# A change to a kernel

A Trainium2 kernel in Tile. Each change is traced through the code before it is run; then its result is given, and at the end why.

## The inputs

From the reference program:

~~~python
D_MODEL = 1024
BATCH = 1
SEQ = 128
DEPTH = 1
DEC_BATCH = 1
DEC_SEQ = 2048
PAST_LEN = 128
GRID_W = 64
N_MIXERS = 2
HGRN_EXPAND = 128
HGRN_HEADS = D_MODEL // HGRN_EXPAND
HGRN_DK = HGRN_EXPAND
HGRN_DV = D_MODEL // HGRN_HEADS
CHUNK = 32
N_HGRN = (DEPTH + N_MIXERS - 1) // N_MIXERS
N_CONV = DEPTH // N_MIXERS
CONV_W = 3
D_FF = 2816
N_MOD = 6
EPS = 1e-6
kernel_name = "hybrid_hgrn2_shortconv_dit_step"
_drawn_inputs = setup_inputs
def setup_inputs(seed: int = 0) -> dict:
    key = jax.random.key(seed)
    ks = jax.random.split(key, 22)
    hk = HGRN_HEADS * HGRN_DK
    hv = HGRN_HEADS * HGRN_DV
    def nrm(k, shape, scale):
        return jax.random.normal(k, shape, jnp.float32) * scale
    return {
        "x_prompt": nrm(ks[0], (BATCH, SEQ, D_MODEL), 1.0),
        "x_sample": nrm(ks[1], (DEC_BATCH, DEC_SEQ, D_MODEL), 1.0),
        "state_hgrn": nrm(ks[2], (DEC_BATCH, N_HGRN, 2, HGRN_HEADS, HGRN_DK, HGRN_DV), 0.5),
        "c": nrm(ks[3], (DEC_BATCH, D_MODEL), 1.0),
        "c_ctx": nrm(ks[4], (D_MODEL,), 1.0),
        "ada_w": nrm(ks[5], (DEPTH, D_MODEL, N_MOD * D_MODEL), 0.5 * D_MODEL ** -0.5),
        "ada_b": nrm(ks[6], (DEPTH, N_MOD * D_MODEL), 0.02),
        "norm_mix_w": 1.0 + nrm(ks[7], (DEPTH, D_MODEL), 0.05),
        "norm_ffn_w": 1.0 + nrm(ks[8], (DEPTH, D_MODEL), 0.05),
        "hgrn_w_in": nrm(ks[9], (N_HGRN, D_MODEL, 3 * hk + 2 * hv), D_MODEL ** -0.5),
        "hgrn_lower_bounds": nrm(ks[10], (2, N_HGRN + 1, hk), 0.1),
        "hgrn_gnorm_w": 1.0 + nrm(ks[11], (N_HGRN, HGRN_DV), 0.05),
        "hgrn_w_out": nrm(ks[12], (N_HGRN, hv, D_MODEL), hv ** -0.5),
        "sconv_w_in": nrm(ks[13], (N_CONV, D_MODEL, 3 * D_MODEL), D_MODEL ** -0.5),
        "sconv_conv_w": nrm(ks[14], (N_CONV, CONV_W, D_MODEL), CONV_W ** -0.5),
        "sconv_conv_b": nrm(ks[15], (N_CONV, D_MODEL), 0.01),
        "sconv_w_out": nrm(ks[16], (N_CONV, D_MODEL, D_MODEL), D_MODEL ** -0.5),
        "ffn_w_up": nrm(ks[17], (DEPTH, D_MODEL, 2 * D_FF), D_MODEL ** -0.5),
        "ffn_conv_w": nrm(ks[18], (DEPTH, CONV_W, D_FF), CONV_W ** -0.5),
        "ffn_conv_b": nrm(ks[19], (DEPTH, D_FF), 0.01),
        "ffn_w_down": nrm(ks[20], (DEPTH, D_FF, D_MODEL), D_FF ** -0.5),
        "final_norm_w": 1.0 + nrm(ks[21], (D_MODEL,), 0.05),
    }
def setup_inputs(seed=0):
    import zlib
    import numpy as np
    out = dict(_drawn_inputs(seed))
    spreads = {}
    factors = {'state_hgrn': 8.0, 'norm_ffn_w': 4.145, 'hgrn_gnorm_w': 5.545, 'ffn_conv_b': 26.512}
    for name, (base, spread) in spreads.items():
        noise = np.random.default_rng([zlib.crc32(name.encode()), seed]).standard_normal(out[name].shape)
        drawn = base * np.exp(spread * noise) if base else spread * noise
        out[name] = __import__('jax').numpy.asarray(drawn.astype(out[name].dtype))
    for name, factor in factors.items():
        out[name] = (out[name] * factor).astype(out[name].dtype)
    return out
~~~

## The kernel

This version passes the check below. Parts that the changes do not touch are left out, as marked.

~~~python
from contextlib import ExitStack
import concourse.bass as bass
import concourse.tile as tile
from concourse import mybir
from concourse.masks import make_identity
from concourse._compat import with_exitstack
F32 = mybir.dt.float32
F16 = mybir.dt.float16
U32 = mybir.dt.uint32
AF = mybir.ActivationFunctionType
ALU = mybir.AluOpType
PSUM = bass.MemoryType.PSUM
DRAM = bass.MemoryType.DRAM
P = 128
D = 1024
KT = D // P
HEADS = 8
NLAT = 2048
NCTX = 128
NTOK = NLAT + NCTX
NCB = 22
ROW = 64
# ... lines 23 to 25 left out
PIECES = [(0, 512), (512, 512), (1024, 512), (1536, 512), (2048, 128)]
CTX = 4
PV_ADAB = 0
PV_NM = 48
PV_NF = 56
PV_FW = 64
# ... lines 32 to 36 left out
PV_N = 209
# ... lines 38 to 53 left out
):
    nc = tc.nc
    V = nc.vector
    A = nc.scalar
    T = nc.tensor
    G = nc.gpsimd
    sb = ctx.enter_context(tc.tile_pool(name="sb", bufs=1))
    ps = ctx.enter_context(tc.tile_pool(name="ps", bufs=4, space=PSUM))
    dr = ctx.enter_context(tc.tile_pool(name="dr", bufs=1, space=DRAM))
    uid = [0]
    def tl(shape, dt, tag, bufs=1):
        uid[0] += 1
        return sb.tile(shape, dt, tag=tag, name=f"{tag}_{uid[0]}", bufs=bufs)
    def pt(shape, tag, dt=F32):
# ... lines 68 to 84 stand in the diff
    V.tensor_copy(I16, I32)
    ones = tl([P, P], F32, "ones")
    G.memset(ones, 1.0)
    mh = tl([P, 4], F32, "mh")
    G.memset(mh, -0.5)
    m32 = tl([P, 512], F32, "m32")
    G.memset(m32, 0.0)
    G.memset(m32.rearrange("p (b c) -> p b c", c=32)[:, :, 0:1], 1.0)
    mk = tl([P, 2, 64], F32, "mk")
    G.memset(mk, 1.0)
    for hf in range(2):
        sl = slice(64 * hf, 64 * hf + 64)
        G.affine_select(out=mk[sl, 0], in_=mk[sl, 0], compare_op=ALU.is_ge, fill=0.0,
                        base=0, pattern=[[1, 64]], channel_multiplier=-1)
        G.affine_select(out=mk[sl, 1], in_=mk[sl, 1], compare_op=ALU.is_ge, fill=0.0,
                        base=0, pattern=[[-1, 64]], channel_multiplier=1)
# ... lines 101 to 103 left out
    pv = tl([P, PV_N], F32, "pv")
    nc.sync.dma_start(pv, pvec)
    cst = tl([P, 2, KT], F32, "cst")
    lbx = tl([P, 2, 2, 8], F32, "lbx")
    lbv = pv[:, PV_LB : PV_LB + 32].rearrange("p (d i h) -> p d i h", d=2, i=2)
    lbm = tl([P, 2, 8], F32, "lbm")
    V.tensor_tensor(lbm, lbv[:, :, 0], lbv[:, :, 1], ALU.max)
    for i in range(2):
        V.tensor_tensor(lbx[:, :, i], lbv[:, :, i], lbm, ALU.subtract)
    A.activation(lbx, lbx, AF.Exp)
    V.tensor_tensor(lbm, lbx[:, :, 0], lbx[:, :, 1], ALU.add)
    V.reciprocal(lbm, lbm)
# ... lines 116 to 125 stand in the diff
    cws = tl([P, 66], F32, "cws")
    V.tensor_scalar_mul(cws, pv[:, PV_CW : PV_CW + 66], IWS)
    mod = tl([P, 48, 2], F32, "mod")
    def ada_add(j0, j1, acc):
        V.tensor_tensor(
            mod[:, j0:j1], acc,
            pv[:, PV_ADAB + j0 : PV_ADAB + j1].unsqueeze(2).to_broadcast([P, j1 - j0, 2]),
            ALU.add)
    def ada_first(chunk):
        pr = [pt([2, 512], "pj") for _ in range(2)]
        for k in range(KT):
            raw = rt([P, D], F32, "wp")
            nc.sync.dma_start(raw, ada01[chunk, k])
            for i in range(2):
                T.matmul(pr[i], cst[:, :, k], raw[:, i * 512 : (i + 1) * 512],
                         start=(k == 0), stop=(k == KT - 1))
        row = rt([2, D], F32, "wr")
        for i in range(2):
            A.activation(row[:, i * 512 : (i + 1) * 512], pr[i], AF.Copy)
        pc = pt([P, KT, 2], "sc")
        for k in range(KT):
            T.transpose(pc[:, k], row[:, k * P : (k + 1) * P], I32[:2, :2])
        ada_add(8 * chunk, 8 * chunk + 8, pc)
    def ada_one(j):
        raw = rt([P, D], F32, "wr")
        nc.sync.dma_start(raw, adaT[(j - 16) * P : (j - 15) * P, :])
        for s in range(2):
            junk = rt([P, D], F16, "og")
            V.scalar_tensor_tensor(junk, raw, 1.0, cs[s], ALU.mult, ALU.mult,
                                   accum_out=mod[:, j, s : s + 1])
    wmod = tl([P, 2, 8, 2], F32, "wmod")
    def norm_scale(i, col, chunk):
# ... lines 158 to 174 stand in the diff
        pr = pt([1, 512], "pj")
        for k in range(KT):
            sq = rt([P, 512], F32, tags[k % len(tags)])
            A.activation(sq[:, :n], xs[k][:, :n], AF.Square)
            T.matmul(pr[:, :n], ones[:, 0:1], sq[:, :n], start=(k == 0), stop=(k == KT - 1))
        row = rt([1, 512], F32, "og")
        A.activation(row[:, :n], pr[:, :n], AF.Copy)
        pss = pt([P, 4], "sc")
        for j in range(nb):
            T.matmul(pss[:, j : j + 1], row[:, j * P : (j + 1) * P], ones[0:1, 0:1],
                     start=True, stop=True)
        return pss
    def sumsq(xs, n, tags, eng):
        nb = n // P
        acc = rt([P, 512], F32, tags[2])
        A.activation(acc[:, :n], xs[0][:, :n], AF.Square)
        for k in range(1, KT):
            sq = rt([P, 512], F32, tags[k % 2])
            A.activation(sq[:, :n], xs[k][:, :n], AF.Square)
            eng.tensor_tensor(acc[:, :n], acc[:, :n], sq[:, :n], ALU.add)
        pss = pt([P, 4], "sc")
        for j in range(nb):
            T.matmul(pss[:, j : j + 1], acc[:, j * P : (j + 1) * P], ones[:, 0:1],
                     start=True, stop=True)
        return pss
    def modulated(xs, bc, n, i, chunk, s, alloc, ttag):
        hs = []
# ... lines 202 to 211 left out
    def load_w(src, dsthi, dstlo, scale=WS):
# ... lines 213 to 215 left out
        if isinstance(scale, float):
            A.activation(dsthi, r3, AF.Copy, scale=scale)
        else:
            A.activation(dsthi, r3, AF.Identity, scale=scale)
        V.scalar_tensor_tensor(dstlo, r3, scale, dsthi, ALU.mult, ALU.subtract)
    def mm3(out, whl, hhl, n, first, last):
        T.matmul(out, whl[0], hhl[:, 0, :n], start=first, stop=False)
        T.matmul(out, whl[0], hhl[:, 1, :n], start=False, stop=False)
        T.matmul(out, whl[1], hhl[:, 0, :n], start=False, stop=last)
    H = {}
    XS = {}
    def load_x(p):
        t0, n = PIECES[p]
# ... lines 229 to 267 stand in the diff
        return t.rearrange("p (b h c) -> p b h c", h=2, c=64)
    def qtr(t):
        return t.rearrange("p (b h g c) -> p b h g c", h=2, g=2, c=32)
    PC = {}
    spill = {}
    WT = {}
    def head_weights(hd):
        wq = []
        for i in range(3):
            w = rt([P, 2, KT, P], F16, "wp")
            load_w(w_in[hd, i], w[:, 0], w[:, 1])
            wq.append(w)
        wvg = [rt([P, KT, 2 * P], F16, "wp") for _ in range(2)]
        for i in range(2):
# ... lines 282 to 288 stand in the diff
        small = n != 512
        wq, wvg = WT[hd]
        st = PC.setdefault((hd, p), {})
        for i in ((0, 1), (2,))[part]:
            pj = pt([P, 512], "pj")
            for k in range(KT):
                mm3(pj[:, :n], (wq[i][:, 0, k], wq[i][:, 1, k]), hp[k], n, k == 0, k == KT - 1)
# ... lines 296 to 305 stand in the diff
        sg = tl([P, n], F32, "sgc", 2) if small else rt([P, 512], F32, "sg")
        for j0 in range(0, nb, 2):
            m = min(2, nb - j0)
            pj = pt([P, 2, 2, P], "pj")
            for jj in range(m):
                tok = slice((j0 + jj) * P, (j0 + jj + 1) * P)
                o = pj[:, :, jj, :]
                for k in range(KT):
                    T.matmul(o, hp[k][:, 0, tok], wvg[0][:, k], start=(k == 0), stop=False)
                    T.matmul(o, hp[k][:, 0, tok], wvg[1][:, k], start=False, stop=False)
                    T.matmul(o, hp[k][:, 1, tok], wvg[0][:, k], start=False, stop=(k == KT - 1))
            A.activation(vt[:, j0 * P : (j0 + m) * P].rearrange("p (b c) -> p b c", c=P),
                         pj[:, 0, :m], AF.Copy, scale=IWS)
            A.activation(sg[:, j0 * P : (j0 + m) * P].rearrange("p (b c) -> p b c", c=P),
# ... lines 320 to 344 stand in the diff
        D32 = W5[:, :, :, :, last]
        rD = tl([P, 2, 2, 2, 1], F32, "rD", 2)
        Dh = tl([P, 2, 2, 1], F32, "Dh", 2)
# ... lines 348 to 375 stand in the diff
        st = PC[hd, p]
        c = slice(u * nt, (u + 1) * nt)
        if u == 0:
            if p != CTX:
                st["op"] = rt([P, 512], F32, "op")
# ... lines 381 to 411 stand in the diff
                    cc_ = slice(j * P + 64 * hf, j * P + 64 * hf + 64)
# ... lines 413 to 466 stand in the diff
        n = nb * P
# ... lines 468 to 481 stand in the diff
                                   ALU.mult, ALU.mult)
        o16 = rt([P, 2, 512], F16, "o16")
        A.activation(o16[:, 0, :n], og[:, :n], AF.Copy)
        V.tensor_tensor(o16[:, 1, :n], og[:, :n], o16[:, 0, :n], ALU.subtract)
        st["o16"] = o16
    def turn(hd, p):
        nb = PIECES[p][1] // P
        n = nb * P
        o16 = PC[hd, p]["o16"]
        pT = pt([P, 2, 512], "sc", F16)
        for i in range(2):
            for j in range(nb):
                c = slice(j * P, (j + 1) * P)
                T.transpose(pT[:, i, c], o16[:, i, c], I16)
        oT = rt([P, 2, 512], F16, "oT")
        A.activation(oT[:, :, :n], pT[:, :, :n], AF.Copy)
        sp = dr.tile([P, 2, n], F16, tag=f"sp{hd}_{p}", name=f"sp{hd}_{p}")
        nc.sync.dma_start(sp, oT[:, :, :n])
        spill[hd, p] = sp
    def back(hd, p):
        st = PC[hd, p]
        if p == CTX - 1:
            SB = rt([P, 4, P], F32, "SB")
            nc.sync.dma_start(SB[:, 3], state[1, hd])
            st["SB"] = SB
        SB, op, kvb, qb, D128 = st["SB"], st["op"], st["kvb"], st["qb"], st["D128b"]
        if p > 0:
            SBn = rt([P, 4, P], F32, "SB")
            PC[hd, p - 1]["SB"] = SBn
        for j in range(3, -1, -1):
            dst = SB[:, j - 1] if j > 0 else (SBn[:, 3] if p > 0 else None)
# ... lines 513 to 568 stand in the diff
    for i, chunk in enumerate((2, 5)):
        V.tensor_scalar_mul(g64[:, i], mod[:, 8 * chunk : 8 * chunk + 8], IWS)
    wo = []
    for m in range(KT):
        w = rt([P, 2, KT, P], F16, "wp")
        load_w(w_out[m], w[:, 0], w[:, 1], gw64)
        wo.append(w)
    X = {}
# ... lines 577 to 593 stand in the diff
        t0, n = PIECES[p]
        X[p] = []
        for m in range(KT):
            x = tl([P, 512], F32, "H", 32) if n == 512 else tl([P, n], F32, "Hc", 8)
            nc.sync.dma_start(x, xT[m * P : (m + 1) * P, t0 : t0 + n])
            X[p].append(x)
    def project(p, heads, ms=range(KT)):
        n = PIECES[p][1]
        s = int(p == CTX)
        for m in ms:
            pj = pt([P, 512], "pj")
            for k in heads:
                mm3(pj[:, :n], (wo[m][:, 0, k], wo[m][:, 1, k]), OG[p, k], n,
                    k == heads[0], k == heads[-1])
            x = X[p][m]
# ... lines 609 to 664 stand in the diff
        cbias = pv[:, PV_CB + cb : PV_CB + cb + 1]
        pa = pt([P, 512], "pj")
        pg = pt([P, 512], "pj")
        for pp, w in ((pa, wa), (pg, wg)):
            for k in range(KT):
# ... lines 670 to 676 stand in the diff
                               ALU.mult, ALU.add)
        V.scalar_tensor_tensor(y3[:, :, : row - 1], a3[:, :, 1:], w2, y3[:, :, : row - 1],
                               ALU.mult, ALU.add)
        A.activation(y[:, :n], y[:, :n], AF.Silu)
        V.scalar_tensor_tensor(y[:, :n], pg[:, :n], IWS, y[:, :n], ALU.mult, ALU.mult)
        u = rt([P, 2, 512], F16, utag)
# ... lines 683 to 688 stand in the diff
            wa = rt([P, 2, KT, P], F16, "wp")
            load_w(w_up[cb, 0], wa[:, 0], wa[:, 1])
            wg = rt([P, 2, KT, P], F16, "wp")
            load_w(w_up[cb, 1], wg[:, 0], wg[:, 1])
            ws.append((wa, wg))
        wd = []
        for cb in (c2, c2 + 1):
# ... lines 696 to 714 stand in the diff
    from concourse.bass_utils import run_bass_kernel_spmd as run
    g = {k: np.asarray(v) for k, v in inputs.items()}
    f = np.ascontiguousarray
    def cols(a):
        return a.reshape(-1, P).T
    xT = f(np.concatenate([g["x_sample"][0], g["x_prompt"][0]], axis=0).T)
    ada01 = f(g["ada_w"][0][:, : 2 * D].reshape(KT, P, 2, D).transpose(2, 0, 1, 3))
    adaT = f(g["ada_w"][0][:, 2 * D :].T)
    cc = f(np.concatenate([g["c"], g["c_ctx"][None]], axis=0))
# ... lines 724 to 733 left out
    state = f(g["state_hgrn"][0, 0])
# ... lines 735 to 738 left out
    args = {k: nc.dram_tensor(k, a.shape, mybir.dt.from_np(a.dtype), kind="ExternalInput").ap()
            for k, a in arrays.items()}
    for k, shape in outs.items():
        args[k] = nc.dram_tensor(k, shape, F32, kind="ExternalOutput").ap()
# ... lines 743 to 747 left out
~~~

## The check

Each version is built for the chip and then run in the instruction-level simulator with its race detector on. The run must end, and the outputs must be finite and agree with the reference within bounds. A version can fail by a data race, a semaphore race, a deadlock, NaN or inf, wrong values, a read of memory that it has not written, or a refusal by the build. The simulator fills memory that was never written with NaN and refuses most reads of bytes that still belong to an earlier tile. Tile gives a tile its slot at its first write; tiles of one tag take their slots in the order in which the code first writes them, while other ready work may be reordered; a deadlock over slots is found when the kernel is built. The race detector takes semaphore waits and drains, with what follows from them, as order. Queue order serves between TensorE's matmuls and transposes, except in the row-tile case below; on another engine it does not order a compute instruction's write after an earlier compute instruction's read, whatever the distance. It also counts as data races, when nothing orders them, two engines on one PSUM bank and 32-partition quadrant, reads included; two matmuls from different row tiles of one tiling mode into one bank and quadrant; and two Pool instructions in which different Q7 cores both read or both write the same 16 partitions, the cores being counted from each operand's start partition. A wait on an engine's compute instruction covers its earlier compute instructions. Most reads of SBUF or PSUM bytes last written under another tensor's name are refused, padding included.

## Change 1, to the kernel above

~~~diff
--- before.py
+++ after.py
@@ -68,17 +68,29 @@
         uid[0] += 1
         return ps.tile(shape, dt, tag=tag, name=f"{tag}_{uid[0]}", bufs=4)
     BUFS = {
-        "q": 2, "f": 4, "v": 2, "k": 1, "W": 1, "V": 1, "qh": 1, "kh": 1, "ks": 1, "kT": 1,
+        "q": 2, "f": 2, "v": 2, "k": 1, "W": 1, "V": 1, "qh": 1, "kh": 1, "kT": 1,
         "SB": 2, "og": 1, "o16": 1, "oT": 1,
         "op": 5, "qb": 4, "kvb": 4, "sg": 5,
-        "qi": 2, "qx": 1, "kx": 1, "Am": 2, "SF": 3,
+        "q3": 2, "k3": 1, "qx": 1, "Am": 2, "SF": 3,
         "wp": 8, "wr": 2,
     }
     def rt(shape, dt, tag):
         return tl(shape, dt, tag, BUFS[tag])
-    EV = ["q", "q", "f", "f", "f", "f", "v", "v"]
-    OD = ["k", "W", "V", "qh", "kh", "ks", "kT", "op"]
     LV = ["op", "qb", "kvb", "sg"]
+    def eight(group, shape, dt):
+        if group == "lv":
+            return lambda k: rt(shape, dt, LV[k % 4])
+        tags = {"even": ["q", "q", "v", "v", "f", None, "f", None],
+                "odd": ["k", "W", "V", "qh", "kh", "kT", "k3", "op"]}[group]
+        pair = []
+        def get(k):
+            if tags[k] is None:
+                return pair[-1][:, 1]
+            if tags[k] == "f":
+                pair.append(rt([P, 2] + shape[1:], dt, "f"))
+                return pair[-1][:, 0]
+            return rt(shape, dt, tags[k])
+        return get
     I32 = tl([P, P], F32, "I32")
     make_identity(nc, I32)
     I16 = tl([P, P], F16, "I16")
@@ -116,10 +128,8 @@
     V.tensor_tensor(lbm, lbm, lbx[:, :, 0], ALU.mult)
     c0 = tl([P, 2, 8], F32, "c0")
     c1 = tl([P, 2, 8], F32, "c1")
-    c1n = tl([P, 2, 8], F32, "c1n")
     V.tensor_scalar(c0, lbm, 0.5, 0.5, ALU.mult, ALU.add)
     V.tensor_scalar(c1, lbm, -0.5, 0.5, ALU.mult, ALU.add)
-    V.tensor_scalar(c1n, lbm, 0.5, -0.5, ALU.mult, ALU.add)
     A.activation(cst, pv[:, PV_C : PV_C + 16].rearrange("p (s k) -> p s k", s=2), AF.Silu)
     gw64 = tl([P, 1], F32, "gw64")
     V.tensor_scalar_mul(gw64, pv[:, PV_GN : PV_GN + 1], WS)
@@ -158,17 +168,18 @@
         V.scalar_tensor_tensor(
             wmod[:, i], mod[:, 8 * chunk : 8 * chunk + 8], 1.0,
             pv[:, col : col + 8].unsqueeze(2).to_broadcast([P, 8, 2]), ALU.add, ALU.mult)
-    def rstd_bc(pss, n):
+    def rstd_bc(pss, n, tag):
         nb = n // P
         r = tl([P, 4], F32, "rs", 2)
         V.tensor_scalar(r[:, :nb], pss[:, :nb], 1.0 / D, EPS, ALU.mult, ALU.add)
         r2 = tl([P, 4], F32, "rs2", 2)
         G.tensor_tensor(r2[:, :nb], r[:, :nb], mh[:, :nb], ALU.pow)
+        dg = rt([P, 4, P], F32, tag)
+        V.tensor_tensor(dg[:, :nb], I32.unsqueeze(1).to_broadcast([P, nb, P]),
+                        r2[:, :nb].unsqueeze(2).to_broadcast([P, nb, P]), ALU.mult)
         bc = pt([P, 512], "sc")
         for j in range(nb):
-            dg = tl([P, P], F32, "dg", 1)
-            V.tensor_scalar_mul(dg, I32, r2[:, j : j + 1])
-            T.matmul(bc[:, j * P : (j + 1) * P], ones, dg, start=True, stop=True)
+            T.matmul(bc[:, j * P : (j + 1) * P], ones, dg[:, j], start=True, stop=True)
         return bc
     def sumsq_pe(xs, n, tags):
         nb = n // P
@@ -229,39 +240,23 @@
         XS[p] = []
         if p == CTX:
             xc = rt([P, KT, n], F32, "wr")
+            get = lambda k: xc[:, k]
+        else:
+            get = eight(("even", "odd", "lv", "lv")[p], [P, 512], F32)
         for k in range(KT):
-            if p == CTX:
-                x = xc[:, k]
-            else:
-                x = rt([P, 512], F32, (EV, OD, LV + LV, LV + LV)[p][k])
+            x = get(k)
             nc.sync.dma_start(x[:, :n], xT[k * P : (k + 1) * P, t0 : t0 + n])
             XS[p].append(x)
     def norm1(p, pss):
         n = PIECES[p][1]
-        bc = rstd_bc(pss, n)
+        bc = rstd_bc(pss, n, "o16")
         def alloc(k):
             if n == 512:
                 return tl([P, 2, 512], F16, "H", 32)
             return tl([P, 2, n], F16, "Hc", 8)
         H[p] = modulated(XS[p], bc, n, 0, 0, int(p == CTX), alloc, ["SB"])
     SQ = ["o16", "oT", "og", "SB"]
-    load_x(0)
-    ps0 = sumsq_pe(XS[0], 512, SQ)
-    ada_first(1)
-    ada_first(0)
-    norm_scale(0, PV_NM, 1)
-    load_x(1)
-    norm1(0, ps0)
     SQ3 = ["o16", "oT", "og"]
-    norm1(1, sumsq(XS[1], 512, SQ3, V))
-    load_x(2)
-    load_x(CTX)
-    cs = []
-    for s in range(2):
-        t = rt([P, D], F32, "wp")
-        nc.sync.dma_start(t, cc[s : s + 1, :].partition_broadcast(P))
-        A.activation(t, t, AF.Silu)
-        cs.append(t)
     def blk(t):
         return t.rearrange("p (b h c) -> p b h c", h=2, c=32)
     def half(t):
@@ -282,7 +277,7 @@
             load_w(w_in[hd, 3 + i], wvg[0][:, :, i * P : (i + 1) * P],
                    wvg[1][:, :, i * P : (i + 1) * P])
         WT[hd] = (wq, wvg)
-    def project_in(hd, p, part):
+    def project_in(hd, p, part, mid=()):
         t0, n = PIECES[p]
         nb = n // P
         hp = H[p]
@@ -296,10 +291,15 @@
             if i == 0:
                 st["q"] = tl([P, n], F32, "qc", 1) if small else rt([P, 512], F32, "q")
                 A.activation(st["q"], pj[:, :n], AF.Silu, scale=IWS)
+                run(mid)
             else:
-                ft = tl([P, n], F32, "fc", 2) if small else rt([P, 512], F32, "f")
+                d = i - 1
+                if d == 0:
+                    st["f"] = tl([P, 2, n], F32, "fc", 1) if small else rt([P, 2, 512], F32, "f")
+                ft = st["f"][:, d]
                 A.activation(ft, pj[:, :n], AF.Tanh, scale=0.5 * IWS)
-                st["f", i - 1] = ft
+                A.activation(ft, ft, AF.Identity, bias=c0[:, d, hd : hd + 1],
+                             scale=c1[:, d, hd : hd + 1])
         if part == 0:
             return
         vt = tl([P, n], F32, "vc", 1) if small else rt([P, 512], F32, "v")
@@ -320,25 +320,20 @@
                          pj[:, 1, :m], AF.Silu, scale=IWS)
         st["v"] = vt
         st["sg"] = sg
-    def direction(hd, nb, d, qt, th, tiles):
+    def direction(nb, d, qt, f, k_, W, Vs, qh, kh, D128):
         n = nb * P
         a = d
         b = 1 - d
-        k_, W, Vs, qh, kh, ks, qi, qx, kx, D128 = tiles
-        V.tensor_scalar(k_, th, c1n[:, d, hd : hd + 1], c1[:, d, hd : hd + 1],
-                        ALU.mult, ALU.add)
-        V.tensor_scalar(th, th, c1[:, d, hd : hd + 1], c0[:, d, hd : hd + 1],
-                        ALU.mult, ALU.add)
         if d == 0:
-            V.tensor_tensor_scan(W, m32[:, :n], th, 1.0, ALU.max, ALU.mult)
+            V.tensor_tensor_scan(W, m32[:, :n], f, 1.0, ALU.max, ALU.mult)
             V.memset(Vs[:, n - 1 : n], 1.0)
-            V.tensor_tensor_scan(Vs[:, : n - 1][:, ::-1], th[:, 1:n][:, ::-1],
+            V.tensor_tensor_scan(Vs[:, : n - 1][:, ::-1], f[:, 1:n][:, ::-1],
                                  m32[:, 1:n], 1.0, ALU.mult, ALU.max)
             last = 31
         else:
-            V.tensor_tensor_scan(W[:, ::-1], m32[:, :n], th[:, ::-1], 1.0, ALU.max, ALU.mult)
+            V.tensor_tensor_scan(W[:, ::-1], m32[:, :n], f[:, ::-1], 1.0, ALU.max, ALU.mult)
             V.memset(Vs[:, 0:1], 1.0)
-            V.tensor_tensor_scan(Vs[:, 1:n], th[:, : n - 1], m32[:, 1:n], 1.0,
+            V.tensor_tensor_scan(Vs[:, 1:n], f[:, : n - 1], m32[:, 1:n], 1.0,
                                  ALU.mult, ALU.max)
             last = 0
         W5 = qtr(W)
@@ -348,28 +343,10 @@
         V.reciprocal(rD[:, :nb, :, :, 0], D32)
         V.tensor_tensor(Dh[:, :nb, :, 0], D32[:, :, :, 0], D32[:, :, :, 1], ALU.mult)
         V.tensor_tensor(D128, Dh[:, :nb, 0], Dh[:, :nb, 1], ALU.mult)
-        ha, hb = a, b
-        q5, k5, V5 = qtr(qt), qtr(k_), qtr(Vs)
-        qh5, kh5 = qtr(qh), qtr(kh)
-        qi5, ks5 = qtr(qi), qtr(ks)
-        qx4 = qx.rearrange("p b (g c) -> p b g c", g=2)
-        kx4 = kx.rearrange("p b (g c) -> p b g c", g=2)
-        def bc32(t, h, g):
-            return t[:, :nb, h, g].to_broadcast([P, nb, 32])
-        DW = W5[:, :, :, :, last : last + 1]
         V.tensor_tensor(blk(qh)[:, :, b], blk(qt)[:, :, b], blk(W)[:, :, b], ALU.mult)
         V.tensor_tensor(blk(kh)[:, :, a], blk(k_)[:, :, a], blk(Vs)[:, :, a], ALU.mult)
-        for h, dst in ((ha, qi5[:, :, ha]), (hb, qx4)):
-            V.tensor_tensor(dst[:, :, a], q5[:, :, h, a], W5[:, :, h, a], ALU.mult)
-            V.tensor_tensor(dst[:, :, b], qh5[:, :, h, b], bc32(DW, h, a), ALU.mult)
-            V.tensor_tensor(qh5[:, :, h, a], dst[:, :, a], bc32(rD, h, a), ALU.mult)
-        for h, dst in ((hb, ks5[:, :, hb]), (ha, kx4)):
-            V.tensor_tensor(dst[:, :, b], k5[:, :, h, b], V5[:, :, h, b], ALU.mult)
-            V.tensor_tensor(dst[:, :, a], kh5[:, :, h, a], bc32(DW, h, b), ALU.mult)
-            V.tensor_tensor(kh5[:, :, h, b], dst[:, :, b], bc32(rD, h, b), ALU.mult)
-        V.tensor_tensor(half(qi)[:, :, hb], qx, Dh[:, :nb, ha].to_broadcast([P, nb, 64]), ALU.mult)
-        V.tensor_tensor(half(ks)[:, :, ha], kx, Dh[:, :nb, hb].to_broadcast([P, nb, 64]), ALU.mult)
-    def unit(hd, p, u):
+        return W5, W5[:, :, :, :, last : last + 1], rD, Dh
+    def unit1(hd, p, u):
         t0, n = PIECES[p]
         nb = min(2, n // P)
         nt = nb * P
@@ -381,31 +358,59 @@
                 st["qb"] = rt([P, 512], F32, "qb")
                 st["kvb"] = rt([P, 512], F32, "kvb")
             else:
-                st["op"] = tl([P, n], F32, "opc", 2)
-                st["qb"] = rt([P, 256], F32, "qi")
+                st["op"] = tl([P, n], F32, "opc", 1)
+                st["qb"] = tl([P, n], F32, "qbc", 1)
             st["D128b"] = tl([P, 4, 1], F32, "D128b", 6)
-        if p == 0 and u == 0:
-            S0 = rt([P, 2, P], F32, "SF")
-            nc.sync.dma_start(S0[:, 0], state[0, hd])
-            st["SF"] = S0
-        vt = st["v"][:, c]
         k_ = rt([P, 2, 256], F32, "k")
         W = rt([P, 2, 256], F32, "W")
         Vs = rt([P, 2, 256], F32, "V")
         qh = rt([P, 2, 256], F32, "qh")
         kh = rt([P, 2, 256], F32, "kh")
-        ks = rt([P, 2, 256], F32, "ks")
-        qx = rt([P, 2, 2, 64], F32, "qx")
-        kx = rt([P, 2, 2, 64], F32, "kx")
-        qif = rt([P, 256], F32, "qi")
-        D128f = tl([P, 2, 1], F32, "D128f", 2)
+        q3 = rt([P, 2, 3, 64], F32, "q3")
+        k3 = rt([P, 2, 2, 3, 64], F32, "k3")
+        qx = rt([P, 2, 64], F32, "qx")
+        D128f = tl([P, 2, 1], F32, "D128f", 3)
+        st["u", u] = {"q3": q3, "D128f": D128f}
+        qt = st["q"][:, c]
+        f = st["f"][:, :, c]
+        V.tensor_scalar(k_[:, :, :nt], f, -1.0, 1.0, ALU.mult, ALU.add)
+        for d in range(2):
+            a = d
+            b = 1 - d
+            ha, hb = a, b
+            D128 = D128f[:, :nb] if d == 0 else st["D128b"][:, u * nb : (u + 1) * nb]
+            kd, Wd, Vd, qhd, khd = (t[:, d, :nt] for t in (k_, W, Vs, qh, kh))
+            W5, DW, rD, Dh = direction(nb, d, qt, f[:, d], kd, Wd, Vd, qhd, khd, D128)
+            q5, k5, V5, qh5, kh5 = qtr(qt), qtr(kd), qtr(Vd), qtr(qhd), qtr(khd)
+            kk = k3[:, d, :nb].rearrange("p b h (g c) -> p b h g c", g=2)
+            k64 = kk[:, :, 2:0:-1] if d == 0 else kk[:, :, 1::-1]
+            def bc32(t, g):
+                return t[:, :nb, :, g].to_broadcast([P, nb, 2, 32])
+            V.tensor_tensor(k64[:, :, :, b], k5[:, :, :, b], V5[:, :, :, b], ALU.mult)
+            V.tensor_tensor(k64[:, :, :, a], kh5[:, :, :, a], bc32(DW, b), ALU.mult)
+            V.tensor_tensor(kh5[:, :, :, b], k64[:, :, :, b], bc32(rD, b), ALU.mult)
+            V.tensor_tensor(k3[:, d, :nb, 2 * d], k3[:, d, :nb, 2 - 2 * d],
+                            Dh[:, :nb, hb].to_broadcast([P, nb, 64]), ALU.mult)
+            if d == 0:
+                q64 = q3[:, :nb].rearrange("p b h (g c) -> p b h g c", g=2)[:, :, 1::-1]
+                V.tensor_tensor(q64[:, :, :, a], q5[:, :, :, a], W5[:, :, :, a], ALU.mult)
+                V.tensor_tensor(q64[:, :, :, b], qh5[:, :, :, b], bc32(DW, a), ALU.mult)
+                V.tensor_tensor(qh5[:, :, :, a], q64[:, :, :, a], bc32(rD, a), ALU.mult)
+                V.tensor_tensor(q3[:, :nb, 2], q3[:, :nb, 0],
+                                Dh[:, :nb, ha].to_broadcast([P, nb, 64]), ALU.mult)
+            else:
+                qb = st["qb"][:, c]
+                qb5 = qtr(qb)
+                qx4 = qx[:, :nb].rearrange("p b (g c) -> p b g c", g=2)
+                for h, dst in ((ha, qb5[:, :, ha]), (hb, qx4)):
+                    V.tensor_tensor(dst[:, :, a], q5[:, :, h, a], W5[:, :, h, a], ALU.mult)
+                    V.tensor_tensor(dst[:, :, b], qh5[:, :, h, b],
+                                    DW[:, :, h, a].to_broadcast([P, nb, 32]), ALU.mult)
+                    V.tensor_tensor(qh5[:, :, h, a], dst[:, :, a],
+                                    rD[:, :nb, h, a].to_broadcast([P, nb, 32]), ALU.mult)
+                V.tensor_tensor(half(qb)[:, :, hb], qx[:, :nb],
+                                Dh[:, :nb, ha].to_broadcast([P, nb, 64]), ALU.mult)
         tsc = pt([P, 3, 2, 64], "sc")
-        for d in range(2):
-            qi = qif[:, :nt] if d == 0 else st["qb"][:, c]
-            D128 = D128f[:, :nb] if d == 0 else st["D128b"][:, u * nb : (u + 1) * nb]
-            direction(hd, nb, d, st["q"][:, c], st["f", d][:, c],
-                      (k_[:, d, :nt], W[:, d, :nt], Vs[:, d, :nt], qh[:, d, :nt], kh[:, d, :nt],
-                       ks[:, d, :nt], qi, qx[:, d, :nb], kx[:, d, :nb], D128))
         for d in range(2):
             for j in range(nb):
                 for hf in range(2):
@@ -413,54 +418,75 @@
                     T.matmul(tsc[64 * hf : 64 * hf + 64, d, j], kh[:, d, cc_], qh[:, d, cc_],
                              start=True, stop=True)
         for j in range(nb):
-            for d in range(2):
-                T.matmul(tsc[64 * d : 64 * d + 64, 2, j], kx[:, d, j], qx[:, d, j],
-                         start=True, stop=True)
+            T.matmul(tsc[0:64, 2, j], k3[:, 0, j, 2], q3[:, j, 0], start=True, stop=True)
+            T.matmul(tsc[64:128, 2, j], k3[:, 1, j, 0], qx[:, j], start=True, stop=True)
         pk = pt([P, 2, 256], "sc")
         for d in range(2):
             for j in range(nb):
-                cc_ = slice(j * P, (j + 1) * P)
-                T.transpose(pk[:, d, cc_], ks[:, d, cc_], I32)
+                ks = k3[:, d, j, d : d + 2].rearrange("p h c -> p (h c)")
+                T.transpose(pk[:, d, j * P : (j + 1) * P], ks, I32)
         V.copy_predicated(sel[:, :, :nb], mku.unsqueeze(2).to_broadcast([P, 2, nb, 64]),
                           tsc[:, :2, :nb])
-        Am = rt([P, 2, 2, 64], F32, "Am")
+        Am = tl([P, 1, 2, 64], F32, "Amc") if nb == 1 else rt([P, 2, 2, 64], F32, "Am")
         for hf in range(2):
             sl = slice(64 * hf, 64 * hf + 64)
             V.tensor_tensor(Am[sl, :nb, hf], sel[sl, 0, :nb], sel[sl, 1, :nb], ALU.add)
             A.activation(Am[sl, :nb, 1 - hf], tsc[sl, 2, :nb], AF.Copy)
-        kT = rt([P, 2, 256], F32, "kT")
+        kT = tl([P, 2, nt], F32, "kTc") if nb == 1 else rt([P, 2, 256], F32, "kT")
         A.activation(kT[:, :, :nt], pk[:, :, :nt], AF.Copy)
+        st["u", u].update(Am=Am, kT=kT)
+    def unit2(hd, p, u):
+        t0, n = PIECES[p]
+        nb = min(2, n // P)
+        nt = nb * P
+        st = PC[hd, p]
+        un = st["u", u]
+        c = slice(u * nt, (u + 1) * nt)
+        if p == 0 and u == 0:
+            S0 = rt([P, 2, P], F32, "SF")
+            nc.sync.dma_start(S0[:, 0], state[0, hd])
+            st["SF"] = S0
+        vt = st["v"][:, c]
         pkv = pt([P, 2, 256], "sc")
         for d in range(2):
             for j in range(nb):
                 cc_ = slice(j * P, (j + 1) * P)
-                T.matmul(pkv[:, d, cc_], kT[:, d, cc_], vt[:, cc_], start=True, stop=True)
+                T.matmul(pkv[:, d, cc_], un["kT"][:, d, cc_], vt[:, cc_], start=True, stop=True)
         if p == CTX:
             so = tl([P, 2, P], F32, "so", 1)
             A.activation(so, pkv[:, :, :P], AF.Copy)
             nc.sync.dma_start(st_out[:, hd].rearrange("d p c -> p d c"), so)
-        else:
-            A.activation(st["kvb"][:, c], pkv[:, 1], AF.Copy)
-            SF = st["SF"]
-            fin = p == CTX - 1 and u == 1
-            if not fin:
-                Sn = rt([P, 2, P], F32, "SF")
-                if u == 0:
-                    st["SF"] = Sn
-                else:
-                    PC[hd, p + 1]["SF"] = Sn
-            V.scalar_tensor_tensor(SF[:, 1], SF[:, 0], D128f[:, 0], pkv[:, 0, :P],
+            return
+        A.activation(st["kvb"][:, c], pkv[:, 1], AF.Copy)
+        SF = un["SF"] = st["SF"]
+        D128f = un["D128f"]
+        fin = p == CTX - 1 and u == 1
+        if not fin:
+            Sn = rt([P, 2, P], F32, "SF")
+            if u == 0:
+                st["SF"] = Sn
+            else:
+                PC[hd, p + 1]["SF"] = Sn
+        V.scalar_tensor_tensor(SF[:, 1], SF[:, 0], D128f[:, 0], pkv[:, 0, :P], ALU.mult, ALU.add)
+        if not fin:
+            V.scalar_tensor_tensor(Sn[:, 0], SF[:, 1], D128f[:, 1], pkv[:, 0, P:],
                                    ALU.mult, ALU.add)
-            if not fin:
-                V.scalar_tensor_tensor(Sn[:, 0], SF[:, 1], D128f[:, 1], pkv[:, 0, P:],
-                                       ALU.mult, ALU.add)
+    def unit3(hd, p, u):
+        t0, n = PIECES[p]
+        nb = min(2, n // P)
+        nt = nb * P
+        st = PC[hd, p]
+        un = st["u", u]
+        c = slice(u * nt, (u + 1) * nt)
+        vt = st["v"][:, c]
         po = pt([P, 256], "sc")
         for j in range(nb):
             cc_ = slice(j * P, (j + 1) * P)
-            T.matmul(po[:, cc_], Am[:, j].rearrange("p h c -> p (h c)"), vt[:, cc_],
+            T.matmul(po[:, cc_], un["Am"][:, j].rearrange("p h c -> p (h c)"), vt[:, cc_],
                      start=True, stop=(p == CTX))
             if p != CTX:
-                T.matmul(po[:, cc_], qif[:, cc_], SF[:, j], start=False, stop=True)
+                T.matmul(po[:, cc_], un["q3"][:, j, 1:3].rearrange("p h c -> p (h c)"), un["SF"][:, j],
+                         start=False, stop=True)
         A.activation(st["op"][:, c], po[:, :nt], AF.Copy)
     def norm_gate(hd, p):
         nb = PIECES[p][1] // P
@@ -468,14 +494,14 @@
         st = PC[hd, p]
         op, sg = st["op"], st["sg"]
         ss = tl([P, 4], F32, "ss", 2)
+        og = rt([P, 512], F32, "og")
         for j in range(nb):
-            jk = tl([P, P], F32, "jk", 1)
-            A.activation(jk, op[:, j * P : (j + 1) * P], AF.Square, accum_out=ss[:, j : j + 1])
+            c = slice(j * P, (j + 1) * P)
+            A.activation(og[:, c], op[:, c], AF.Square, accum_out=ss[:, j : j + 1])
         r = tl([P, 4], F32, "rs", 2)
         V.tensor_scalar(r[:, :nb], ss[:, :nb], 1.0 / P, EPS, ALU.mult, ALU.add)
         r2 = tl([P, 4], F32, "rs2", 2)
         G.tensor_tensor(r2[:, :nb], r[:, :nb], mh[:, :nb], ALU.pow)
-        og = rt([P, 512], F32, "og")
         for j in range(nb):
             c = slice(j * P, (j + 1) * P)
             V.scalar_tensor_tensor(og[:, c], op[:, c], r2[:, j : j + 1], sg[:, c],
@@ -513,56 +539,88 @@
             if dst is not None:
                 V.scalar_tensor_tensor(dst, SB[:, j], D128[:, j], kvb[:, j * P : (j + 1) * P],
                                        ALU.mult, ALU.add)
+    def back_out(hd, p):
+        st = PC[hd, p]
+        op, qb, SB = st["op"], st["qb"], st["SB"]
         po = pt([P, 512], "sc")
         for j in range(3, -1, -1):
             c = slice(j * P, (j + 1) * P)
             T.matmul(po[:, c], qb[:, c], SB[:, j], start=True, stop=True)
         V.tensor_tensor(op, po, op, ALU.add)
         norm_gate(hd, p)
-    def steps(hd):
-        pv_ = hd - 1
-        U = lambda h, p, u: (lambda: unit(h, p, u))
-        B = lambda h, p: (lambda: back(h, p))
-        N = lambda h, p: (lambda: norm_gate(h, p))
-        TU = lambda h, p: (lambda: turn(h, p))
-        out = {
-            (0, 0): [U(pv_, 3, 0)],
-            (0, 1): [U(pv_, 3, 1), U(pv_, CTX, 0)],
-            (1, 0): [B(pv_, 3), U(hd, 0, 0)],
-            (1, 1): [TU(pv_, 3), B(pv_, 2), U(hd, 0, 1)],
-            (2, 0): [TU(pv_, 2), B(pv_, 1), U(hd, 1, 0)],
-            (2, 1): [TU(pv_, 1), B(pv_, 0), U(hd, 1, 1)],
-            (3, 0): [TU(pv_, 0), N(pv_, CTX), U(hd, 2, 0)],
-            (3, 1): [TU(pv_, CTX), U(hd, 2, 1)],
-        }
-        if hd == 0:
-            for key in ((0, 0), (0, 1)):
-                out[key] = []
-            for key in ((1, 0), (1, 1), (2, 0), (2, 1), (3, 0), (3, 1)):
-                out[key] = out[key][-1:]
-        return out
+    def scan_steps(hd):
+        u1 = lambda p, u: (unit1, hd, p, u)
+        u2 = lambda p, u: (unit2, hd, p, u)
+        u3 = lambda p, u: (unit3, hd, p, u)
+        bk = lambda p: (back, hd, p)
+        bo = lambda p: (back_out, hd, p)
+        tu = lambda p: (turn, hd, p)
+        return [
+            ([], []),
+            ([], []),
+            ([], [u1(0, 0)]),
+            ([u2(0, 0)], [u1(0, 1)]),
+            ([u3(0, 0), u2(0, 1)], [u1(1, 0)]),
+            ([u3(0, 1), u2(1, 0)], [u1(1, 1)]),
+            ([u3(1, 0), u2(1, 1)], [u1(2, 0)]),
+            ([u3(1, 1), u2(2, 0)], [u1(2, 1)]),
+            ([u3(2, 0), u2(2, 1)], [u1(3, 0)]),
+            ([u3(2, 1), u2(3, 0)], [u1(3, 1)]),
+            ([u3(3, 0), u2(3, 1), bk(3)], [bo(3)], [u1(CTX, 0)]),
+            ([u3(3, 1), u2(CTX, 0), bk(2)], []),
+            ([u3(CTX, 0), tu(3), bo(2), bk(1)], []),
+            ([tu(2), bo(1), bk(0)], []),
+            ([tu(1), bo(0)], []),
+            ([tu(0)], [(norm_gate, hd, CTX)]),
+            ([tu(CTX)], []),
+        ]
+    NSEG = 8
+    before, mid, after = {}, {}, {}
+    for hd in range(HEADS):
+        for i, (x, *y, z) in enumerate(scan_steps(hd)):
+            before.setdefault(hd * NSEG + i, []).extend(x)
+            mid.setdefault(hd * NSEG + i, []).extend(y[0] if y else [])
+            after.setdefault(hd * NSEG + i, []).extend(z)
+    def run(items):
+        for f, *args in items:
+            f(*args)
     nada = [16]
+    load_x(0)
+    ps0 = sumsq_pe(XS[0], 512, SQ3 + ["SB"])
+    ada_first(1)
+    ada_first(0)
+    norm_scale(0, PV_NM, 1)
+    load_x(1)
+    norm1(0, ps0)
     head_weights(0)
+    norm1(1, sumsq(XS[1], 512, SQ3, V))
+    load_x(2)
+    load_x(CTX)
+    cs = []
+    for s in range(2):
+        t = rt([P, D], F32, "wp")
+        nc.sync.dma_start(t, cc[s : s + 1, :].partition_broadcast(P))
+        A.activation(t, t, AF.Silu)
+        cs.append(t)
     for hd in range(HEADS):
-        after = steps(hd)
         for p in range(CTX):
             if hd == 0 and p > 0:
                 norm1(p + 1, sumsq(XS[p + 1], PIECES[p + 1][1], SQ3, V))
                 if p == 1:
                     load_x(3)
             for part in range(2):
-                project_in(hd, p, part)
-                if (p, part) == (3, 0) and hd + 1 < HEADS:
-                    pass
-                for f in after[p, part]:
-                    f()
+                i = hd * NSEG + 2 * p + part
+                run(before[i])
+                project_in(hd, p, part, mid.get(i, []))
+                if (p, part) == (3, 1):
+                    project_in(hd, CTX, 0)
+                    project_in(hd, CTX, 1)
+                    if hd + 1 < HEADS:
+                        head_weights(hd + 1)
+                run(after[i])
                 if hd > 0 and nada[0] < 48:
                     ada_one(nada[0])
                     nada[0] += 1
-        project_in(hd, CTX, 0)
-        project_in(hd, CTX, 1)
-        if hd + 1 < HEADS:
-            head_weights(hd + 1)
     ada_add(16, 48, mod[:, 16:48])
     norm_scale(1, PV_NF, 4)
     g64 = tl([P, 2, 8, 2], F32, "g64")
@@ -577,17 +635,19 @@
     H2 = {}
     OG = {}
     hc = []
-    def load_og(p, heads, tags):
+    def load_og(p, heads, group):
         n = PIECES[p][1]
+        if p == CTX:
+            ogc = rt([P, HEADS, 2, n], F16, "wr")
+            get = lambda k: ogc[:, k]
+        elif group is None:
+            get = lambda k: tl([P, 2, 512], F16, "H", 32)
+        elif len(heads) == 1:
+            get = lambda k: rt([P, 2, 512], F16, group)
+        else:
+            get = eight(group, [P, 2, 512], F16)
         for k in heads:
-            if p == CTX:
-                if k == 0:
-                    OG[p, -1] = rt([P, HEADS, 2, n], F16, "wr")
-                t = OG[p, -1][:, k]
-            elif tags is None:
-                t = tl([P, 2, 512], F16, "H", 32)
-            else:
-                t = rt([P, 2, 512], F16, tags[k])
+            t = get(k)
             nc.sync.dma_start(t, spill[k, p])
             OG[p, k] = t
     def load_res(p):
@@ -609,56 +669,54 @@
             V.scalar_tensor_tensor(x, pj[:, :n], g64[:, 0, m, s : s + 1], x, ALU.mult, ALU.add)
     EARLY = list(range(HEADS - 1))
     LATE = [HEADS - 1]
-    hd = HEADS - 1
-    tail = [
-        lambda: unit(hd, 3, 0),
-        lambda: (unit(hd, 3, 1), unit(hd, CTX, 0)),
-        lambda: back(hd, 3),
-        lambda: (turn(hd, 3), back(hd, 2)),
-        lambda: (turn(hd, 2), back(hd, 1)),
-        lambda: (turn(hd, 1), back(hd, 0)),
-        lambda: (turn(hd, 0), norm_gate(hd, CTX)),
-        lambda: turn(hd, CTX),
-    ]
+    step = HEADS * NSEG
     for p in (0, 1):
         load_og(p, EARLY, None)
         load_res(p)
         for i in range(4):
-            project(p, EARLY, (2 * i, 2 * i + 1))
-            tail[4 * p + i]()
-    def norm2(p):
+            run(before.get(step, []))
+            project(p, EARLY, (2 * i,))
+            run(mid.get(step, []))
+            project(p, EARLY, (2 * i + 1,))
+            run(after.get(step, []))
+            step += 1
+    run(before.get(step, []))
+    def norm2(p, tags=SQ3, dtag="o16"):
         n = PIECES[p][1]
         s = int(p == CTX)
-        bc = rstd_bc(sumsq(X[p], n, ["og", "o16", "oT"], G), n)
-        def alloc(k):
-            if p < 2:
-                return rt([P, 2, 512], F16, LV[k % 4])
-            if p < CTX:
-                return rt([P, 2, 512], F16, (EV if p == 2 else OD)[k])
-            if k % 2 == 0:
-                hc.append(rt([P, 2, 2, n], F16, "qi" if k < 4 else "Am"))
-            return hc[-1][:, k % 2]
+        bc = rstd_bc(sumsq(X[p], n, tags, V), n, dtag)
+        if p < CTX:
+            alloc = eight(("lv", "lv", "even", "odd")[p], [P, 2, 512], F16)
+        else:
+            hs = [rt([P, 2, 2, n], F16, t) for t in ("q3", "q3", "Am", "Am")]
+            alloc = lambda k: hs[k // 2][:, k % 2]
         H2[p] = modulated(X[p], bc, n, 1, 3, s, alloc, ["SB"])
-    for p in range(len(PIECES)):
-        if p < 2:
-            load_og(p, LATE, EV if p == 0 else OD)
-            project(p, LATE)
-        else:
-            load_og(p, EARLY + LATE, EV if p == 2 else OD)
-            load_res(p)
-            project(p, EARLY + LATE)
-        norm2(p)
-    def final_norm(p):
-        t0, n = PIECES[p]
-        bc = rstd_bc(sumsq(X[p], n, ["op", "qb", "kvb"], G), n)
+    for p in (0, 1):
+        load_og(p, LATE, ("q", "k")[p])
+        project(p, LATE)
+    load_og(2, EARLY + LATE, "even")
+    load_res(2)
+    project(2, EARLY + LATE)
+    norm2(0)
+    load_og(3, EARLY + LATE, "odd")
+    load_res(3)
+    project(3, EARLY + LATE)
+    norm2(1)
+    load_og(CTX, EARLY + LATE, None)
+    load_res(CTX)
+    project(CTX, EARLY + LATE)
+    norm2(2)
+    def final_norm(p, c, n):
+        t0 = PIECES[p][0] + c
+        xs = [x[:, c : c + n] for x in X[p]]
+        bc = rstd_bc(sumsq(xs, n, ["op", "qb", "kvb"], V), n, "qb")
         for m in range(KT):
             y = rt([P, 512], F32, LV[m % 4])
-            V.scalar_tensor_tensor(y[:, :n], X[p][m], pv[:, PV_FW + m : PV_FW + m + 1],
+            V.scalar_tensor_tensor(y[:, :n], xs[m], pv[:, PV_FW + m : PV_FW + m + 1],
                                    bc[:, :n], ALU.mult, ALU.mult)
             nc.sync.dma_start(yT[m * P : (m + 1) * P, t0 : t0 + n], y[:, :n])
-    def up(cb, p, wa, wg, utag):
-        n = PIECES[p][1]
-        hp = H2[p]
+    def up(cb, p, c, n, wa, wg, utag):
+        hp = [h[:, :, c : c + n] for h in H2[p]]
         w0 = cws[:, cb : cb + 1]
         w1 = cws[:, 22 + cb : 23 + cb]
         w2 = cws[:, 44 + cb : 45 + cb]
@@ -670,7 +728,7 @@
                 mm3(pp[:, :n], (w[:, 0, k], w[:, 1, k]), hp[k], n, k == 0, k == KT - 1)
         y = rt([P, 512], F32, "SB")
         A.activation(y[:, :n], pa[:, :n], AF.Identity, bias=cbias, scale=w1)
-        row = ROW if n == 512 else n
+        row = ROW if p != CTX else n
         y3 = y[:, :n].rearrange("p (r c) -> p r c", c=row)
         a3 = pa[:, :n].rearrange("p (r c) -> p r c", c=row)
         V.scalar_tensor_tensor(y3[:, :, 1:], a3[:, :, : row - 1], w0, y3[:, :, 1:],
@@ -683,6 +741,16 @@
         A.activation(u[:, 0, :n], y[:, :n], AF.Copy)
         V.tensor_tensor(u[:, 1, :n], y[:, :n], u[:, 0, :n], ALU.subtract)
         return u
+    def down(wd, us, p, c, n):
+        s = int(p == CTX)
+        for m in range(KT):
+            pd = pt([P, 512], "sc")
+            for i in range(2):
+                mm3(pd[:, :n], (wd[i][:, 0, m], wd[i][:, 1, m]), us[i], n, i == 0, i == 1)
+            x = X[p][m][:, c : c + n]
+            V.scalar_tensor_tensor(x, pd[:, :n], g64[:, 1, m, s : s + 1], x, ALU.mult, ALU.add)
+    late = []
+    num = 0
     for c2 in range(0, NCB, 2):
         ws = []
         for cb in (c2, c2 + 1):
@@ -696,19 +764,25 @@
             w = rt([P, 2, KT, P], F16, "wp")
             load_w(w_down[cb], w[:, 0], w[:, 1])
             wd.append(w)
-        for p, (t0, n) in enumerate(PIECES):
-            s = int(p == CTX)
-            us = [up(c2 + i, p, ws[i][0], ws[i][1], (("o16", "oT"), ("og", "sg"))[i][p % 2])
-                  for i in range(2)]
-            for m in range(KT):
-                pd = pt([P, 512], "sc")
-                for i in range(2):
-                    mm3(pd[:, :n], (wd[i][:, 0, m], wd[i][:, 1, m]), us[i], n, i == 0, i == 1)
-                x = X[p][m]
-                V.scalar_tensor_tensor(x, pd[:, :n], g64[:, 1, m, s : s + 1], x,
-                                       ALU.mult, ALU.add)
+        if c2 < NCB - 2:
+            order = [(p, 0, n) for p, (t0, n) in enumerate(PIECES)]
+        else:
+            order = [(0, 0, 512), (1, 0, 512), (2, 0, 512), (CTX, 0, NCTX), (3, 0, 256),
+                     (3, 256, 256)]
+        for p, c, n in order:
+            us = [up(c2, p, c, n, ws[0][0], ws[0][1], ("o16", "oT")[num % 2])]
+            for f in late:
+                f()
+            late = []
+            us.append(up(c2 + 1, p, c, n, ws[1][0], ws[1][1], ("og", "sg")[num % 2]))
+            num += 1
+            if c2 == 0 and p < 2:
+                norm2(p + 3, (("oT", "SB", "sg"), ("o16", "SB", "og"))[p], "SB")
+            late.append(lambda wd=wd, us=us, p=p, c=c, n=n: down(wd, us, p, c, n))
             if c2 == NCB - 2:
-                final_norm(p)
+                late.append(lambda p=p, c=c, n=n: final_norm(p, c, n))
+    for f in late:
+        f()
 def kernel(**inputs):
     import numpy as np
     import concourse.bacc as bacc
~~~

### Trace

**Step 1. The diff, hunk by hunk.**
- `BUFS`: "f" 4 to 2 (tiles double), "ks", "qi", "kx" go, "q3" 2 and "k3" 1 come. `eight` replaces `EV`/`OD`.
- `c1n` goes.
- `rstd_bc` takes a tag for one `dg` of [P, 4, P]; tag "dg" goes.
- `load_x` and `norm1` use `eight` and "o16"; the prologue moves lower.
- `project_in` takes `mid`; `st["f"]` holds both directions and applies the affine on ScalarE.
- `direction` shrinks. `unit` splits into `unit1`, `unit2`, `unit3`.
- `norm_gate` squares into "og". `back` splits into `back` and `back_out`.
- `steps` becomes `scan_steps` with `before`, `mid`, `after`.
- `load_og`, the tail, `norm2`, `final_norm`, `up` and `down` are reorganised, the last work being delayed through `late`.

**Step 2. `eight` and the sizes.** For "even", the calls run k = 0..7: q, q, v, v, f(:,0), f(:,1), f(:,0), f(:,1). An "f" tile is [P, 2, 512] F32 or [P, 2, 2, 512] F16, 4096 bytes either way, and two slots make 8192 bytes, as four of 2048 did. "k3" is 2·2·3·64·4 = 3072 bytes and takes a 2048-byte x in `load_x(1)`. "q3" is 1536 bytes and takes `norm2(CTX)`'s 1024.

Space: out go ks 2048, qi 2048, kx 1024, half of qx 512, dg 512, jk 512, one opc 512, c1n 64, which is 7232. In come q3 3072, k3 3072, qbc 512, Amc 512, kTc 1024, which is 7168, plus one small `D128f`. Growth is about nil, so no fuller sum is needed.

**Step 3. `project_in` and `f`.** Is `st["f"]` made before direction 1 writes it? Part 0 covers i = 0, 1, so d = 0 allocates; part 1 covers i = 2, d = 1, and writes `st["f"][:, 1]`. The value is c0 + c1·tanh, and `k_` = 1 − f equals c1 − c1·tanh, because c0 + c1 = 1 by the two `tensor_scalar` lines. The old arithmetic is kept. `run(mid)` executes only at i == 0, hence only in part 0.

**Step 4. `unit1` views.** For d = 0, `kk[:, :, 2:0:-1]` gives storage 2 for h = 0 and 1 for h = 1. Then `k3[:, 0, :nb, 0] = k3[:, 0, :nb, 2]·Dh[hb]`. The transposed pair is `k3[:, 0, j, 0:2]`: half 0 scaled, half 1 plain, as the old `ks` had it. For d = 1, storage 1 and 0 hold h = 0 and 1; index 2 = index 0 scaled; pair 1:3 is half 0 plain, half 1 scaled, again the old layout. The cross matmuls use `k3[:, 0, j, 2]` (half 0 unscaled) and `k3[:, 1, j, 0]` (half 1 unscaled), matching the old `kx`. For q, storage 1 is h = 0, storage 0 is h = 1, storage 2 is scaled h = 1; `q3[:, j, 1:3]` is the old `qi`. Every part read has a writer above it.

**Step 5. The timetable by hand.** Step i of head hd lands in segment 8·hd + i. For head 0:
- segment 8: before u3(2,0), u2(2,1); after u1(3,0).
- segment 9: before u3(2,1), u2(3,0); after u1(3,1).
- segment 10: before u3(3,0), u2(3,1), bk(3); mid bo(3); after u1(CTX,0).
- segment 11: before u3(3,1), u2(CTX,0), bk(2).

Segment 10 is hd = 1, p = 1, part 0, so `mid` does run there, after the q activation.

Slots first. "v" has 2: v of p = 1 of the next head is written in segment 11, after `before[11]` ran u3(3,1), the last reader of v of p = 3. "qb" has 4: the next head's u1(0,0) in `after[10]` takes the slot that bo(3) gave up in mid. "kvb": u2 of the next head at segment 11 follows bk(3) at 10. "SB" has 2: bk(2) at 11 follows bo(3). "o16": tu(3) at 12 stands ahead of bo(2). "Am" has 2: u3(3,0) at 10 frees one before the next head's u1(0,0). "q3": u1(CTX,0) reads its own within `unit1` only. No cycle appears in these.

**Step 6. What does bo(3) read?** `back_out` runs
`V.tensor_tensor(op, po, op, ALU.add)`
over the whole `st["op"]`, [P, 512]. The tile comes from `st["op"] = rt([P, 512], F32, "op")` in `unit1` at u == 0; that line writes nothing. The only write ahead of the add is in `unit3`:
`A.activation(st["op"][:, c], po[:, :nt], AF.Copy)`
with c = 0:256 for u = 0 and 256:512 for u = 1. For p = 3, u3(3,0) runs in `before[10]`, and u3(3,1) runs in `before[11]`. bo(3) stands in `mid[10]`, between the two. Could another line fill columns 256 to 511? `unit2` writes kvb and SF; `back` only reads the `op` entry. None does.

For comparison, bo(2) is at 12 and u3(2,1) at 9, bo(1) and bo(0) come later still: those are whole. Only p = 3 is short.

**Step 7. Does Tile reorder it right?** Tile traces dependencies in the order the code makes the accesses. The later u3(3,1) write of op[:, 256:512] becomes a write after the earlier reads, so it waits for the add and `norm_gate`. The add therefore meets bytes that no instruction has written under this tile. The slot is one of 5 of tag "op", which held x pieces in `load_x(1)`, `load_x(2)` and `load_x(3)`; with p = 0..3 live, the bytes are either another tile's or never written. Each read is refused or gives NaN, and the first is the add on VectorE.

**Step 8. The remaining places.** In the tail, `step` runs 64 to 71 and `run(before.get(step, []))` takes 72, so tu(CTX) of head 7 is issued; the same bo(3) fault recurs at 66. `final_norm` slices `X[p]` at c, and 256-column pieces begin on row multiples of 64, so the conv is not cut inside a row. `late` runs `down` between two `up`s; `us` alternates o16/oT and og/sg by `num`. norm2(3) and norm2(CTX) run after the p = 0 and p = 1 `up`s, ahead of their use at p = 3 and 4; their scratch, ("oT", "SB", "sg") then ("o16", "SB", "og"), avoids the live o16/og and oT/sg.

**Step 9. Forecast.** The slot walk and the sizes give no refusal at build. The fault met first is the add in `back_out(0, 3)` in segment 10: it reads op[:, 256:512] ahead of `unit3(0, 3, 1)`, on every schedule. A read of memory not written by this tile is expected; NaN or wrong values would only follow from it.

Verdict before the run: it reads memory that it has not written, or goes out of bounds (chance of passing: 4 in 100).

### Result

The version read memory that it had not written, or went out of bounds.

~~~text
RuntimeError: Attempt to read data for sbuf tensor op_422_2181 (id: 361) accessed memory that's potentially conflicting with
  - op_175_716 (line 66, id: 162)
~~~

## Trying a fix

Step 6 found this fault. The tensor read, `op_422_2181` (id 361), fits the p = 3 tile whose columns 256 to 511 `bo(3)` adds before `u3(3, 1)` writes them; `op_175_716` (id 162) fits step 7's earlier tenant of tag "op", likely an x piece.

~~~diff
--- before.py
+++ after.py
@@ -567,6 +567,6 @@
             ([u3(2, 0), u2(2, 1)], [u1(3, 0)]),
             ([u3(2, 1), u2(3, 0)], [u1(3, 1)]),
-            ([u3(3, 0), u2(3, 1), bk(3)], [bo(3)], [u1(CTX, 0)]),
-            ([u3(3, 1), u2(CTX, 0), bk(2)], []),
+            ([u3(3, 0), u2(3, 1), bk(3)], [u3(3, 1), bo(3)], [u1(CTX, 0)]),
+            ([u2(CTX, 0), bk(2)], []),
             ([u3(CTX, 0), tu(3), bo(2), bk(1)], []),
             ([tu(2), bo(1), bk(0)], []),
~~~

`u3(3, 1)` now fills columns 256 to 511 just before `bo(3)`, in every head and at tail step 66. Its kT product and SF update come from `u2(3, 1)` in the same segment's `before`. `bo(3)` still frees qb ahead of the next head's `u1(0, 0)` and SB ahead of `bk(2)`; Am and q3 are freed earlier, and no space is added. The remaining risk is a fault in the reworked tail or `late` order that this read hid. Chance of passing: 87 in 100.

The patched version passed the check.

The run confirms that the read is gone, that the build finds no deadlock over slots and that no second fault was hidden; the patched version was not run on a chip. The patch cures the fault: `u3(3, 1)` really writes its half before the add. It gives up only the later place of `u3(3, 1)`, a segment after `u3(3, 0)`. The same list serves every head and the tail, so no other place needs mending.

## Why change 1 failed

The rule comes from the check: most reads of bytes that still belong to an earlier tile are refused, the add on VectorE among them, so every part of a tile must be written ahead of such a read of the whole.

In the passing kernel `U(pv_, 3, 1)` at key (0, 1) stood before `B(pv_, 3)` at (1, 0), and the old `unit` held the write itself.

By the code a chip would be harmed as well (not run): `norm_gate` would take stale bytes, and the late write could not mend `o16`.

The trace in hindsight. Step 6 decided it.

Step 2 is false where it says "which is 7168" and "Growth is about nil". The listed tiles, 3072 + 3072 + 512 + 512 + 1024, make 8192. Against 7232 removed, growth is 960 bytes before the small `D128f`. The run was built and started, so space was no obstacle.

The result settles step 7's "either another tile's or never written": the bytes were another tile's. Building and reaching the simulator bears out step 5's finding of no slot cycle for the failing version. The views of step 4 and the tail of step 8 are borne out only by the patched version's pass.

To carry over. When one function is split into stages placed in a segment timetable, check for each consumer that reads a whole tile that every stage writing a part of it stands ahead of it, in an earlier list or earlier in the same list, above all where a new `mid` list runs between `before` of one segment and `before` of the next.
